# A change to a kernel

A Trainium2 kernel in Tile for eight cores. Each change is traced through the code before it is run; then its result is given, and at the end why.

## The inputs

From the reference program:

~~~python
D_MODEL = 1024
BATCH = 1
SEQ = 128
DEPTH = 2
DEC_BATCH = 1
DEC_SEQ = 1024
PAST_LEN = 256
GRID_W = 64
N_EVEN = (DEPTH + 1) // 2
N_ODD = DEPTH // 2
A_WIDTH = D_MODEL // 2
HEAD_DIM = 64
N_HEADS_A = A_WIDTH // HEAD_DIM
WIN_H_MAX = 8
WIN_W = 16
B_WIDTH = D_MODEL - A_WIDTH
POOL_WINDOWS = (2, 4, 8, 16)
N_POOL = len(POOL_WINDOWS)
POOL_GROUP = B_WIDTH // N_POOL
C_WIDTH = D_MODEL
CONV_K = 31
D_FF = 2816
FFN_CONV_K = 3
N_MOD = 6
Q_BLOCK = 128
EPS = 1e-6
NEG_INF = -1e30
kernel_name = "hybrid_natten_pool_conformer_dit_step"
_drawn_inputs = setup_float32
def setup_float32(seed: int = 0) -> dict:
    key = jax.random.key(0)
    ks = jax.random.split(key, 32)
    f32 = jnp.float32
    def nrm(k, shape, s):
        return jax.random.normal(k, shape, f32) * s
    def gain(k, shape):
        return 1.0 + 0.02 * jax.random.normal(k, shape, f32)
    D = D_MODEL
    return {
        "x_prompt": nrm(ks[0], (BATCH, SEQ, D), 1.0),
        "x_sample": nrm(ks[1], (DEC_BATCH, DEC_SEQ, D), 1.0),
        "cache_k": nrm(ks[2], (DEC_BATCH, N_EVEN, PAST_LEN, N_HEADS_A, HEAD_DIM), 1.0),
        "cache_v": nrm(ks[3], (DEC_BATCH, N_EVEN, PAST_LEN, N_HEADS_A, HEAD_DIM), 1.0),
        "c": nrm(ks[4], (DEC_BATCH, D), 1.0),
        "c_ctx": nrm(ks[5], (D,), 1.0),
        "norm_mix": gain(ks[6], (DEPTH, D)),
        "norm_ffn": gain(ks[7], (DEPTH, D)),
        "w_mod": nrm(ks[8], (DEPTH, D, N_MOD * D), 0.5 * D ** -0.5),
        "b_mod": nrm(ks[9], (DEPTH, N_MOD * D), 0.02),
        "w_in_ab": nrm(ks[10], (N_EVEN, D, 3 * A_WIDTH + B_WIDTH), D ** -0.5),
        "q_gain": gain(ks[11], (N_EVEN, HEAD_DIM)),
        "k_gain": gain(ks[12], (N_EVEN, HEAD_DIM)),
        "rpb": nrm(ks[13], (N_EVEN, N_HEADS_A, 2 * WIN_H_MAX - 1, 2 * WIN_W - 1), 0.1),
        "pool_w": nrm(ks[14], (N_EVEN, N_POOL, POOL_GROUP, POOL_GROUP), POOL_GROUP ** -0.5),
        "pool_scale": gain(ks[15], (N_EVEN, B_WIDTH)),
        "w_out_ab": nrm(ks[16], (N_EVEN, A_WIDTH + B_WIDTH, D), (A_WIDTH + B_WIDTH) ** -0.5),
        "conv_pw1": nrm(ks[17], (N_ODD, D, 2 * C_WIDTH), D ** -0.5),
        "conv_dw": nrm(ks[18], (N_ODD, CONV_K, C_WIDTH), CONV_K ** -0.5),
        "conv_dw_b": nrm(ks[19], (N_ODD, C_WIDTH), 0.02),
        "conv_ln_g": gain(ks[20], (N_ODD, C_WIDTH)),
        "conv_ln_b": nrm(ks[21], (N_ODD, C_WIDTH), 0.02),
        "conv_pw2": nrm(ks[22], (N_ODD, C_WIDTH, D), C_WIDTH ** -0.5),
        "ffn_w_in": nrm(ks[23], (DEPTH, D, 2 * D_FF), D ** -0.5),
        "ffn_conv_w": nrm(ks[24], (DEPTH, FFN_CONV_K, 2 * D_FF), FFN_CONV_K ** -0.5),
        "ffn_conv_b": nrm(ks[25], (DEPTH, 2 * D_FF), 0.02),
        "ffn_w_out": nrm(ks[26], (DEPTH, D_FF, D), D_FF ** -0.5),
    }
def setup_float32(seed=0):
    import zlib
    import numpy as np
    out = dict(_drawn_inputs(seed))
    spreads = {}
    factors = {'cache_k': 16.342,
     'cache_v': 14.204,
     'norm_mix': 2.806,
     'norm_ffn': 6.423,
     'q_gain': 8.0,
     'k_gain': 9.862,
     'rpb': 64.0,
     'pool_scale': 8.0,
     'conv_dw_b': 24.15,
     'conv_ln_g': 200.0,
     'conv_ln_b': 191.179,
     'ffn_conv_b': 7.008}
    for name, (base, spread) in spreads.items():
        noise = np.random.default_rng([zlib.crc32(name.encode()), seed]).standard_normal(out[name].shape)
        drawn = base * np.exp(spread * noise) if base else spread * noise
        out[name] = __import__('jax').numpy.asarray(drawn.astype(out[name].dtype))
    for name, factor in factors.items():
        out[name] = (out[name] * factor).astype(out[name].dtype)
    return out
def setup_inputs():
    return {k: jnp.asarray(v).astype(jnp.bfloat16) for k, v in setup_float32(0).items()}
~~~

## The kernel

This version passes the check below. Parts that the changes do not touch are left out, as marked.

~~~python
import contextlib
import ml_dtypes
import numpy as np
from concourse import bass, mybir
from concourse.expressions import smax, smin
BF = mybir.dt.bfloat16
F32 = mybir.dt.float32
A = mybir.AluOpType
AF = mybir.ActivationFunctionType
ET = mybir.EngineType
G = [list(range(8))]
EPS = 1e-6
NEG = -1e30
W = 148
WI = 146
SEGS = ((0, 0, 130), (1, 130, 148))
EDGES = (0, 129, 130, 147)
ALL = ("core_a", "core_b", "hbm")
LNEXP = "natural_log_exp_and_others"
SILU = "silu_and_others"
def input_shard_spec():
    return {
        "cache_k": (None, None, None, ALL, None),
        "cache_v": (None, None, None, ALL, None),
        "rpb": (None, ALL, None, None),
        "c": (None, ALL),
        "c_ctx": (ALL,),
        "w_mod": (None, ALL, None),
    }
def band_tables():
    tab = np.zeros((4, 128, 6, 128), np.float32)
    def window(n, w):
        m = np.zeros((n, n), np.float64)
        for t in range(n):
            lo = min(max(t - w // 2, 0), n - 1)
            hi = min(max(t - w // 2 + w - 1, 0), n - 1)
            m[lo : hi + 1, t] = 1.0 / (hi - lo + 1)
            m[t, t] -= 1.0
        return m
# ... lines 40 to 62 left out
def const_blob():
# ... lines 64 to 68 left out
    flip[0:64] = np.tile(np.eye(64)[::-1], (1, 2))
    parts = [
# ... lines 71 to 74 left out
        np.tile(np.eye(32), (4, 1)),
    ]
    return np.concatenate(parts, 1).astype(ml_dtypes.bfloat16)
def kernel(tc, ins, outs):
# ... lines 79 to 90 left out
    rpbs = nc.dram_tensor("rpb_pad", [15, 128], BF)
    def dep(inst, name, sync=True):
        cls = mybir.DependencyClass.Sync if sync else mybir.DependencyClass.NoSync
        tc.add_manual_dep(inst, name, mybir.DependencyInfo(cls, mybir.DependencyReason.DATA), reason="order")
    with contextlib.ExitStack() as es:
        P1 = es.enter_context(tc.sbuf_pool(name="persist", bufs=1))
        RING = es.enter_context(tc.sbuf_pool(name="ring", bufs=21))
        early = es.enter_context(contextlib.ExitStack())
        WK = early.enter_context(tc.sbuf_pool(name="work", bufs=3))
        psum = {}
        def psum_phase(name, **bufs):
            if "es" in psum:
                psum["es"].close()
            psum["es"] = contextlib.ExitStack()
            pool = psum["es"].enter_context(tc.psum_pool(name=name, bufs=8, reuse_waits="tile"))
            psum["pool"] = pool
            psum["bufs"] = bufs
        def mm(shape, dt=F32, tag="mm"):
            return psum["pool"].tile(shape, dt, tag=tag, name=tag, bufs=psum["bufs"][tag])
        def P(shape, dt, name, tag=None):
            return P1.tile(shape, dt, name=name, tag=tag or name)
# ... lines 112 to 118 left out
        def wload(srcs):
            t = RING.tile([128, 8, 256], BF, tag="w", name="w")
# ... lines 121 to 131 left out
            return t
        def kchunk(src2d, c0, k0=0, nk=8):
            def f(t):
                cols = slice(c0, c0 + 256) if isinstance(c0, int) else bass.ds(c0, 256)
                v = src2d[k0 * 128 : (k0 + nk) * 128, cols].rearrange("(k p) n -> p k n", p=128)
                yield t[:, 0:nk, :], v
            return wload(f)
        def mchunk(l, c0, parts=1):
            def f(t):
                v, n = t[:].rearrange("p k n -> p (k n)"), 2048 // parts
                for i in range(parts):
                    yield v[:, i * n : i * n + n], ins["w_mod"][l, :, c0 + i * n : c0 + i * n + n]
            return wload(f)
        rows = {}
        def rowset(name, n):
            t = P([n, 128], BF, "row_" + name)
            state = [0]
            def add(eng, key, ap2d):
                m = ap2d.shape[0]
                eng.dma_start(out=t[state[0] : state[0] + m, :], in_=ap2d)
                rows[key] = (name, state[0])
                state[0] += m
            return t, add
        def kp(ap):
            return ap.rearrange("l (k p) -> (l k) p", p=128)
# ... lines 157 to 170 left out
        nc.scalar.dma_start(out=cc_[:, 1:2], in_=ins["c_ctx"][:].rearrange("(p o) -> p o", o=1))
        def table(name, *after):
            i = nc.scalar.preload_act_table_set(name)
            for a in after:
                dep(i.ins, a.ins.name, sync=False)
            return i
# ... lines 177 to 210 left out
        def load(out, in_):
            smalls.append(lambda: nc.sync.dma_start(out=out, in_=in_))
        def row(add, key, ap):
            smalls.append(lambda: add(nc.sync, key, ap))
        nc.sync.dma_start(out=rpbs[:], in_=rp[:])
# ... lines 216 to 229 left out
        for l in range(2):
# ... lines 231 to 233 left out
            load(fct[l][1][4:48, :], ins["ffn_conv_b"][l].rearrange("(m p) -> m p", p=128))
        def warm(n, cols=512):
            p = mm([128, 512], tag="mm" if "mm" in psum["bufs"] else "op")
            for _ in range(n):
                nc.tensor.matmul(p[:, 0:cols], ones128, ones[:, 0:cols], start=True, stop=True)
        warm(8)
        pars = {}
        def transpose_rows(name, t):
            n = t.shape[0]
            p = mm([128, n], BF, tag="mm" if "mm" in psum["bufs"] else "tp")
            nc.tensor.transpose(p[:], t[:], ident[0:n, 0:n])
            par = P([128, n], F32, "par_" + name)
            nc.vector.tensor_copy(par[:], p[:])
            pars[name] = par
        def pcol(key, i=0, n=1):
            name, r = rows[key]
            return pars[name][:, r + i : r + i + n]
# ... lines 251 to 262 left out
        def modmm(ps, i0, t, n=16):
            for m in range(n):
                nc.tensor.matmul(
                    ps[:, i0 + m, :],
                    t[:, m // 2, (m % 2) * 128 : (m % 2) * 128 + 128],
                    sc[:],
                    start=True,
                    stop=True,
                )
        def modsum(dst, every, bias, between=lambda: None):
            n = dst.shape[1]
            nc.vector.tensor_reduce(
                out=dst.rearrange("p j t -> p (j t)"),
                in_=every[:].rearrange("p r j t -> p (j t) r"),
                axis=mybir.AxisListType.X,
                op=A.add,
            )
            between()
            nc.vector.tensor_tensor(out=dst, in0=dst, in1=bias.unsqueeze(2).broadcast_to([128, n, 2]), op=A.add)
        def coll(dst, src, **kw):
            with tc.collective(replica_groups=G, shared_outs=[dst], sems=1) as cc:
                inc = cc.remote_dma_broadcast_einops(dst, src, remote_sem=cc.sems[0], **kw)
                cc.wait_inc(cc.sems[0], inc, acquire=[dst])
        def gather(dst, src, pat):
            coll(dst[:], src[:], repeat=pat)
        def a2a(dst, src):
            coll(dst[:], src[:], rearrange="R p S f -> S p R f")
        mod = [P([128, 48, 2], F32, "mod0"), P([128, 48, 2], F32, "mod1")]
        def winc(part):
            return [kchunk(ins["w_in_ab"][0], part * 512 + c * 256) for c in range(2)]
# ... lines 293 to 311 left out
        sqs = [WK.tile([128, 2, W], BF, tag="sq2", name="sq2", bufs=4) for _ in range(4)]
# ... lines 313 to 321 left out
        def rsq(dst, src, e=eps):
            n = src.shape[-1]
            t = WK.tile([128, 296], F32, tag="lnv", name="lnv", bufs=2)
            tv = t[:, 0:n]
            nc.scalar.activation(tv, src, AF.Ln, bias=e[:])
            return nc.scalar.activation(dst, tv, AF.Exp, scale=-0.5)
# ... lines 328 to 331 left out
        def xnorm(k2, eng):
            eng.tensor_tensor(
                out=xr[:, 2 * k2 : 2 * k2 + 2, :],
                in0=x0[:, 2 * k2 : 2 * k2 + 2, :],
                in1=rs0[:].unsqueeze(1).broadcast_to([128, 2, W]),
                op=A.mult,
            )
# ... lines 339 to 350 left out
        edge = P([128, 4], F32, "edge")
# ... lines 352 to 354 left out
        def mod_scale(l, chunk, gname, name):
            t = P([128, 8, 2], F32, name)
            g = pcol(gname, 8 * l, 8).unsqueeze(2).broadcast_to([128, 8, 2])
            nc.vector.scalar_tensor_tensor(
                out=t[:], in0=mod[l][:, 8 * chunk : 8 * chunk + 8, :], scalar=1.0, in1=g, op0=A.add, op1=A.mult
            )
            return t
# ... lines 362 to 364 left out
        hf = P([128, 8, W], F32, "hf", tag="Bf")
        def ctx_bc(t, k0):
            return t[:, k0 : k0 + 8, 1:2].broadcast_to([128, 8, 17])
        cx = slice(130, 147)
# ... lines 369 to 372 left out
        for t, src in (
            (band, c_band[bass.ds(gpid, 1)].rearrange("o p b n -> (o p) b n")),
            (edge, c_edge[bass.ds(gpid, 1), :].partition_broadcast(128)),
            (emask, c_em[bass.ds(gpid, 1), :]),
        ):
# ... lines 378 to 401 left out
        kg = P([128, 1], F32, "kg")
        def proj(chunks, hs, mids=None):
            ps = [mm([128, 2, WI]) for _ in range(2)]
            n = len(hs) * 8
# ... lines 406 to 420 left out
        def head_sq(ps):
            sq = WK.tile([128, 2, WI], BF, tag="qsq", name="qsq", bufs=4)
            nc.scalar.activation(sq[:], ps[:], AF.Square)
            return sq
        def head_scale(sq):
            s2 = mm([128, 2 * WI])
            nc.tensor.matmul(s2[:], blk, sq[:].rearrange("p j w -> p (j w)"), start=True, stop=True)
            rr = WK.tile([128, 2, WI], F32, tag="qr", name="qr", bufs=3)
            r = rr[:].rearrange("p j w -> p (j w)")
            rsq(r, s2[:], eps64)
            return rr
        def slots(t, pair, e):
            return t[:, 4 * pair : 4 * pair + 4, :].rearrange("p (t e) w -> p t e w", e=2)[:, :, e, :]
        def k_out(pair, ps, rr):
            for e in range(2):
                o = 64 * e
                w = nc.vector.scalar_tensor_tensor(
                    out=slots(sndk, pair, e),
                    in0=ps[o : o + 64],
                    scalar=kg[o : o + 64],
                    in1=rr[o : o + 64],
                    op0=A.mult,
                    op1=A.mult,
                )
            return w
        qf = [WK.tile([128, 2, WI], F32, tag="qf", name="qf", bufs=2) for _ in range(2)]
        def q_scale(pair, ps, rr):
            nc.vector.scalar_tensor_tensor(out=qf[pair][:], in0=ps[:], scalar=qg[:], in1=rr[:], op0=A.mult, op1=A.mult)
        def q_hi(pair, copy):
            for e in range(2):
                o = 64 * e
                copy[e](slots(sndq, pair, e)[o : o + 64], qf[pair][o : o + 64])
        def q_lo(pair):
            for e in range(2):
                o, u = 64 * e, 64 - 64 * e
                w = nc.vector.tensor_tensor(
                    out=slots(sndq, pair, e)[u : u + 64],
                    in0=qf[pair][o : o + 64],
                    in1=slots(sndq, pair, e)[o : o + 64],
                    op=A.subtract,
                )
            return w
        def one(w, hs, mids=None):
            ps = mm([128, 2, WI])
            n = len(hs) * 8
# ... lines 466 to 487 left out
        def k_fin():
            krr = [head_scale(q) for q in ksq]
            for pair in range(2):
                k_out(pair, kps[pair], krr[pair])
        def q_fin(pair, ps, sq):
            q_scale(pair, ps, head_scale(sq))
            q_hi(pair, (nc.gpsimd.tensor_copy, nc.scalar.copy if pair else nc.gpsimd.tensor_copy))
            if pair:
                bias(1, 0)
                bias(1, 1)
            return q_lo(pair)
        def bias(i, e):
            pm, j0, n = pms[i]
            p = slice(64 * e, 64 * e + 64)
            nc.scalar.copy(mbig[p, j0 + e : j0 + e + n, :], pm[p, 0:n, :])
# ... lines 503 to 530 left out
        for pair, ps in enumerate(vps):
# ... lines 532 to 536 left out
        for pair, ps in enumerate(pps):
            pt = WK.tile([128, 2, WI], BF, tag="pt", name="pt", bufs=2)
# ... lines 539 to 570 left out
        def woutchunk(c0):
            def f(t):
                v = ins["w_out_ab"][0, :, c0 : c0 + 256].rearrange("(w k p) n -> w p k n", w=2, p=64)
                yield t[0:64, :, :], v[0]
                yield t[64:128, :, :], v[1]
            return wload(f)
# ... lines 577 to 579 left out
        dep(kdup.ins, snd_w[0].ins.name, sync=False)
# ... lines 581 to 591 left out
        def blk_info(c):
            if c == 8:
                return None, 0, 0, 0, 128
            s0 = min(max(2 * c - 4, 0), 8) // 2
            interior = 2 <= c <= 5
            nk = 576 if interior else 512
            j0 = 0 if interior else 2 * s0 - 2 * c + 7
            return interior, s0, nk, j0, nk + 256
# ... lines 600 to 616 left out
        def rowmax(c, sp):
            nmx = WK.tile([128, 1], F32, tag="nmx", name="nmx")
            nc.vector.tensor_reduce(
                out=nmx[:], in_=sp[:, 0 : blk_info(c)[4]], axis=mybir.AxisListType.X, op=A.max, negate=True
            )
            return nmx
        def expo(c, sp, nmx):
            tot = blk_info(c)[4]
            pe = WK.tile([128, 832], BF, tag="pe", name="pe")
            nc.scalar.activation(pe[:, 0:tot], sp[:, 0:tot], AF.Exp, bias=nmx[:])
            return pe
        def pieces(c):
            interior, s0, nk, jb, tot = blk_info(c)
            if c == 8:
                return [(0, 128, vt[:, 8, 64:192])]
            out = [(i * 128, 128, vt[:, s0 + i, 64:192]) for i in range(4)]
            out += [(nk + 128 * t, 128, vcr[:, t, :]) for t in range(2)]
            if interior:
                out.append((512, 64, vt[0:64, s0 + 4, 64:192]))
            return out
        def transposes(c, pe):
            pc = pieces(c)
            n = len(pc)
            tp = mm([128, 7, 128], BF, "tp")
            for i, (o, m, _) in enumerate(pc):
                nc.tensor.transpose(tp[:, i, :], pe[:, o : o + 128], ident)
            return tp, n
        def spread(a, copy):
            tp, n = a
            pT = WK.tile([128, 7, 128], BF, tag="pT", name="pT", bufs=3)
            copy(pT[:, 0:n, :], tp[:, 0:n, :])
            return pT
        def weighted(c, pT, op):
            pc = pieces(c)
            for i, (o, m, v) in enumerate(pc):
                nc.tensor.matmul(op, v, pT[0:m, i, :], start=(i == 0), stop=(i == len(pc) - 1))
        def finish(op, dst):
            k = op.shape[1]
            ln = WK.tile([128, 2, 128], F32, tag="dln", name="dln", bufs=2)
            nc.scalar.activation(ln[64:128, 0:k], op[64:128], AF.Ln)
            den = WK.tile([64, 2, 128], F32, tag="den", name="den", bufs=2)
            nc.scalar.activation(den[:, 0:k], ln[64:128, 0:k], AF.Exp, scale=-1.0)
            o, r = op[0:64], den[:, 0:k]
            if dst.shape[-1] == 16:
                o = o.rearrange("p k (r c) -> p (k r) c", c=16)
                r = r.rearrange("p k (r c) -> p (k r) c", c=16)
            return nc.vector.tensor_tensor(out=dst, in0=o, in1=r, op=A.mult)
# ... lines 664 to 677 left out
        def values(c0, c1, copy):
            p = mm([128, 4, 128], BF, "tp")
            for b in range(c0, c1):
                src = rcvv[:, b, 0:128] if b < 8 else vp[:].rearrange("p r c -> p (r c)")
                nc.tensor.transpose(p[:, b - c0, :], src, ident)
            copy(vt[:, c0:c1, 0:128], p[:, 0 : c1 - c0, :])
# ... lines 684 to 693 left out
        def diag(m):
            return nc.gpsimd.tensor_tensor(
                out=dg[:, m],
                in0=i4.unsqueeze(1).broadcast_to([128, 32, 32]),
                in1=wp[:, m].rearrange("p g i -> p (g i)").unsqueeze(2).broadcast_to([128, 32, 32]),
                op=A.mult,
            )
# ... lines 701 to 763 left out
        WK = es.enter_context(tc.sbuf_pool(name="work2", bufs=1))
        def halos(t):
            w = [
                nc.vector.tensor_copy(t[:, 1:8, 130:131], t[:, 0:7, 146:147]),
                nc.vector.tensor_copy(t[:, 0:7, 147:148], t[:, 1:8, 131:132]),
                nc.vector.tensor_copy(t[:, 0:7, 129:130], t[:, 1:8, 1:2]),
                nc.vector.tensor_copy(t[:, 1:8, 0:1], t[:, 0:7, 128:129]),
            ]
            gates.extend(i.ins.name for i in w)
        pre0 = [kchunk(ins["ffn_w_in"][0], c + 256 * j) for j in range(4) for c in (0, 2816)]
        assert not smalls
        halos(snd2)
# ... lines 776 to 782 left out
        for j in range(3):
            warm(2)
            modmm(psb1, 16 * j, wm1[j])
        mineb1 = P([128, 48, 2], F32, "mineb1")
# ... lines 787 to 789 left out
        for l in range(2):
# ... lines 791 to 793 left out
            nc.tensor.transpose(p0[:, 128:176], fct[l][1][:], ident[0:48, 0:48])
            nc.scalar.copy(ft[:], p0[:])
            fcw.append(ft)
        warm(4)
        modsum(mod[0][:, 16:48, :], everyb, pcol("b_mod0", 16, 32))
        A0f = mod_scale(0, 4, "norm_ffn", "A0f")
        class Norm:
            def __init__(self, Asc, l, bchunk, lo, hi, masked, name):
                self.A, self.lo, self.hi, self.n = Asc, lo, hi, hi - lo
                self.l, self.bc, self.masked, self.name = l, bchunk, masked, name
                self.Bf = P([128, 8, W], F32, "Bf_" + name, tag="Bf")
                for ty, s0, s1 in SEGS:
                    s0, s1 = max(s0, lo), min(s1, hi)
                    nc.gpsimd.tensor_copy(
                        self.Bf[:, :, s0:s1],
                        mod[l][:, 8 * bchunk : 8 * bchunk + 8, ty : ty + 1].broadcast_to([128, 8, s1 - s0]),
                    )
                if masked:
                    for i, c in enumerate(EDGES):
                        nc.gpsimd.tensor_scalar(
                            out=self.Bf[:, :, c : c + 1],
                            in0=self.Bf[:, :, c : c + 1],
                            scalar1=edge[:, i : i + 1],
                            scalar2=None,
                            op0=A.mult,
                        )
                self.xA = P([128, 8, W], F32, "xA_" + name, tag="xA")
                self.ss = None
                self.sq = []
            def feed(self, x, k):
                lo, hi, n = self.lo, self.hi, self.n
                if self.ss is None:
                    self.ss = mm([128, W])
                    if self.masked:
                        nc.tensor.matmul(self.ss[:, 0:n], ones[0:1, 0:128], emask[0:1, lo:hi], start=True, stop=False)
                sq = WK.tile([128, W], BF, tag="sqn", name="sqn", bufs=4)
                nc.scalar.activation(sq[:, 0:n], x[:, k, lo:hi], AF.Square, scale=1.0 / 32)
                for ty, s0, s1 in SEGS:
                    s0, s1 = max(s0, lo), min(s1, hi)
                    dst, src, a = self.xA[:, k, s0:s1], x[:, k, s0:s1], self.A[:, k, ty : ty + 1]
                    if ty == (k + 1) % 2:
                        nc.scalar.activation(dst, src, AF.Identity, scale=a)
                    else:
                        nc.gpsimd.tensor_scalar(out=dst, in0=src, scalar1=a, scalar2=None, op0=A.mult)
                self.sq.append((k, sq))
            def stat(self, keep):
                while len(self.sq) > keep:
                    k, sq = self.sq.pop(0)
                    nc.tensor.matmul(
                        self.ss[:, 0 : self.n], ones128, sq[:, 0 : self.n],
                        start=(k == 0 and not self.masked), stop=(k == 7),
                    )
            def finish(self):
                lo, hi, n = self.lo, self.hi, self.n
                self.stat(0)
                rs = P([128, W], F32, "rs_" + self.name, tag="rs")
                self.last = rsq(rs[:, 0:n], self.ss[:, 0:n])
                h = P([128, 8, W], BF, "h_" + self.name, tag="h")
                for k0, k1 in ((0, 1), (1, 2), (6, 8), (2, 4), (4, 6)):
                    e = nc.gpsimd if k0 == 6 else nc.vector
                    sl = slice(k0, k1)
                    e.tensor_tensor(
                        out=self.xA[:, sl, lo:hi],
                        in0=self.xA[:, sl, lo:hi],
                        in1=rs[:, 0:n].unsqueeze(1).broadcast_to([128, k1 - k0, n]),
                        op=A.mult,
                    )
                    w = e.tensor_tensor(
                        out=h[:, sl, lo:hi], in0=self.xA[:, sl, lo:hi], in1=self.Bf[:, sl, lo:hi], op=A.add
                    )
                    if k0 == 6:
                        self.pool_w = w
                warm(6)
                return h
        def residual(dst, x, ps, m, l, chunk, plo, phi):
            for ty, s0, s1 in SEGS:
                s0, s1 = max(s0, plo), min(s1, phi)
                w = nc.vector.scalar_tensor_tensor(
                    out=dst[:, m, s0:s1],
                    in0=ps[:, s0 - plo : s1 - plo],
                    scalar=mod[l][:, 8 * chunk + m, ty : ty + 1],
                    in1=x[:, m, s0:s1],
                    op0=A.mult,
                    op1=A.add,
                )
            return w
        def group_mm(tiles, h, lo, hi, outer):
            ps = [mm([128, hi - lo]) for _ in tiles]
            order = [(k, i) for k in range(8) for i in range(len(tiles))]
            if not outer:
                order = [(k, i) for i in range(len(tiles)) for k in range(8)]
            for k, i in order:
                w, c = tiles[i]
                nc.tensor.matmul(ps[i][:], w[:, k, c : c + 128], h[:, k, lo:hi], start=(k == 0), stop=(k == 7))
            return ps
        n_f0 = Norm(A0f, 0, 3, 0, W, True, "f0")
        x1 = P([128, 8, W], F32, "x1", tag="xb")
        for m in range(8):
            (ps,) = group_mm([(woutc[m // 2], (m % 2) * 128)], rcv2, 0, W, False)
            x1_w = residual(x1, x0, ps, m, 0, 2, 0, W)
            n_f0.feed(x1, m)
            n_f0.stat(2)
        def ffn(l, h, name, after, pre=()):
            pre = list(pre)
            fw = fcw[l]
            table(SILU, after)
            gt = P([128, 22, WI], BF, "gt_" + name, tag="gt")
            def gate_tile(mt, pa, pg):
                cv = []
                for half, ps in ((0, pa), (1, pg)):
                    ch = half * 22 + mt
                    t = WK.tile([128, WI], BF, tag=f"cv{half}", name="cv", bufs=6)
                    nc.scalar.activation(
                        t[:], ps[:, 1:147], AF.Identity, bias=fw[:, 132 + ch : 133 + ch], scale=fw[:, 44 + ch : 45 + ch]
                    )
                    nc.vector.scalar_tensor_tensor(
                        out=t[:], in0=ps[:, 0:146], scalar=fw[:, ch : ch + 1], in1=t[:], op0=A.mult, op1=A.add
                    )
                    nc.vector.scalar_tensor_tensor(
                        out=t[:], in0=ps[:, 2:148], scalar=fw[:, 88 + ch : 89 + ch], in1=t[:], op0=A.mult, op1=A.add
                    )
                    cv.append(t)
                sl = WK.tile([128, WI], BF, tag="sl", name="sl", bufs=5)
                i = nc.scalar.activation(sl[:], cv[0][:], AF.Silu)
                e = nc.vector if mt == 21 else nc.gpsimd
                e.tensor_tensor(out=gt[:, mt, :], in0=sl[:], in1=cv[1][:], op=A.mult)
                return i
            for j in range(11):
                wa = pre.pop(0) if pre else kchunk(ins["ffn_w_in"][l], j * 256)
                wg = pre.pop(0) if pre else kchunk(ins["ffn_w_in"][l], 2816 + j * 256)
                if j == 0:
                    ps = group_mm([(wa, 0), (wg, 0), (wa, 128), (wg, 128)], h, 0, W, True)
                    gate_tile(0, ps[0], ps[1])
                    gate_tile(1, ps[2], ps[3])
                else:
                    for sub in range(2):
                        ps = group_mm([(wa, sub * 128), (wg, sub * 128)], h, 0, W, False)
                        last = gate_tile(2 * j + sub, ps[0], ps[1])
            table(LNEXP, last)
            for mc in range(4):
                ws = [kchunk(ins["ffn_w_out"][l], mc * 256, kb, min(8, 22 - kb)) for kb in (0, 8, 16)]
                for sub in range(2):
                    ps = mm([128, WI])
                    for k in range(22):
                        nc.tensor.matmul(
                            ps[:],
                            ws[k // 8][:, k % 8, sub * 128 : sub * 128 + 128],
                            gt[:, k, :],
                            start=(k == 0),
                            stop=(k == 21),
                        )
                    yield 2 * mc + sub, ps
        h = n_f0.finish()
        GR = ((0, 3), (3, 6), (6, 8))
        Gs = P([128, 8, 212], BF, "Gs", tag="snd1")
        sx_, hx = [], []
        for i, (tag, (m0, m1)) in enumerate(zip(("rcv1", "rcv2", "mbig"), GR)):
            n = (m1 - m0) * 48 + (32 if i == 0 else 0)
            sx_.append(P([128, n], BF, f"sx{i}"))
            hx.append(P([128, 10, n], BF, f"hx{i}", tag=tag))
        Bg = WK.tile([128, 8, 4, 206], BF, name="Bg", tag="Bg")
        every1 = P([128, 8, 48, 2], F32, "every1", tag="xs_in")
        for t in [x[:, 0:10:9, :] for x in hx] + [Gs[:, :, 208:212]]:
            dep(nc.gpsimd.memset(t, 0.0).ins, n_f0.pool_w.ins.name, sync=False)
        cC = es.enter_context(contextlib.ExitStack())
        cc = cC.enter_context(
# ... lines 960 to 964 left out
        cc.wait_inc(cc.sems[0], inc, acquire=[every1[:]])
        modsum(mod[1][:], every1, pcol("b_mod1", 0, 48))
        A1m = mod_scale(1, 1, "norm_mix", "A1m")
        A1f = mod_scale(1, 4, "norm_ffn", "A1f")
        n_m1 = Norm(A1m, 1, 0, 1, 147, False, "m1")
        for m in range(5, 8):
            dep(diag(m).ins, n_f0.pool_w.ins.name, sync=False)
        x2 = P([128, 8, W], F32, "x2", tag="xa")
        for m, ps in ffn(0, h, "f0", n_f0.last, pre0):
            x2_w = residual(x2, x1, ps, m, 0, 5, 1, 147)
            n_m1.feed(x2, m)
            n_m1.stat(1)
        xe = sx_[0][:, 144:176].rearrange("p (m e) -> p m e", e=4)
        nc.vector.tensor_copy(xe[:, :, 0:2], x2[:, :, 1:132:130])
        nc.vector.tensor_copy(xe[:, :, 2:4], x2[:, :, 128:147:18])
        wa1, wg1 = [], []
        for c in range(4):
            wa1.append(kchunk(ins["conv_pw1"][0], c * 256))
            wg1.append(kchunk(ins["conv_pw1"][0], 1024 + c * 256))
        h1 = n_m1.finish()
        table(SILU, n_m1.last)
        def glu(m, pa, pg):
            th = WK.tile([128, WI], F32, tag="th", name="th", bufs=2)
            t = nc.scalar.activation(th[:], pg[:], AF.Tanh, scale=0.5)
            for d0, s0, n in ((16, 0, 128), (176, 130, 16)):
                w = nc.vector.scalar_tensor_tensor(
                    out=Gs[:, m, d0 : d0 + n], in0=th[:, s0 : s0 + n], scalar=1.0, in1=pa[:, s0 : s0 + n],
                    op0=A.add, op1=A.mult,
                )
            return t, w
        def send(i):
            m0, m1 = GR[i]
            v = sx_[i][:, 0 : (m1 - m0) * 48].rearrange("p (m t e) -> p m t e", t=3, e=16)
            for j, c in enumerate((16, 128, 176)):
                w = nc.vector.tensor_copy(v[:, :, j, :], Gs[:, m0:m1, c : c + 16])
            inc = cc.remote_dma_broadcast_einops(
                hx[i][:, 1:9, :], sx_[i][:], remote_sem=cc.sems[1 + i], repeat="R p f -> S p R f"
            )
            return inc, w
        def receive(i, inc):
            cc.wait_inc(cc.sems[1 + i], inc, acquire=[hx[i][:]])
            m0, m1 = GR[i]
            for off, js, c, st in ((0, slice(1, 3), 0, 160), (2, slice(0, 3, 2), 144, 48)):
                v = hx[i][:, bass.ds(vpid + off, 1), 0 : (m1 - m0) * 48]
                v = v.rearrange("p o (m t e) -> p (o m) t e", t=3, e=16)
                d = Gs[:, m0:m1, c : c + 16]
                dst = bass.AP(d.tensor, d.offset, [d.ap[0], d.ap[1], [st, 2], [1, 16]])
                nc.vector.tensor_copy(dst, v[:, :, js, :])
        dve, act, pool = nc.vector.tensor_copy, nc.scalar.copy, nc.gpsimd.tensor_copy
        todo = [[(j // 4, j % 4) for j in range(16)] for _ in GR]
        def shifts(i, pat):
            m0, m1 = GR[i]
            for ch in pat:
                g, t = todo[i].pop(0)
                q = (g + t) % 4
                e = {"d": dve, "a": act, "p": pool}[ch]
                e(Bg[32 * q : 32 * q + 32, m0:m1, g, :], Gs[32 * g : 32 * g + 32, m0:m1, t : t + 206])
        ordered2 = es.enter_context(contextlib.ExitStack())
        ordered2.enter_context(tc.manual_schedule(engines={ET.Activation, ET.DVE, ET.Pool}))
        ps = group_mm([(wa1[0], 0), (wg1[0], 0), (wa1[0], 128), (wg1[0], 128)], h1, 1, 147, True)
        glu(0, ps[0], ps[1])
        glu(1, ps[2], ps[3])
        wp2 = [kchunk(ins["conv_pw2"][0], c * 256) for c in range(2)]
        def pw1(m):
            o = (m % 2) * 128
            ps = group_mm([(wa1[m // 2], o), (wg1[m // 2], o)], h1, 1, 147, False)
            return glu(m, ps[0], ps[1])
        pw1(2)
        inc0, w = send(0)
        gates.append(w.ins.name)
        wp2.append(kchunk(ins["conv_pw2"][0], 512))
        pw1(3)
# ... lines 1037 to 1042 left out
        pw1(6)
        shifts(0, "add")
        t_w, _ = pw1(7)
        inc2, w = send(2)
        gates.append(w.ins.name)
        wp2.append(kchunk(ins["conv_pw2"][0], 768))
        pre1 = [kchunk(ins["ffn_w_in"][1], c + 256 * j) for j in range(3) for c in (0, 2816)]
        shifts(0, "aadd")
        table(LNEXP, t_w)
        receive(1, inc1)
        shifts(1, "dpdadpddpddadpdd")
# ... lines 1054 to 1060 left out
        def lnsum(m):
            for d, x in ((mu, xcv), (ssq, sq8)):
                nc.tensor.matmul(
                    d, ones128, x[:, m, :], start=(m == 0 and d is mu), stop=(m == 7), skip_group_check=True
                )
# ... lines 1066 to 1068 left out
        n_f1 = Norm(A1f, 1, 3, 0, W, True, "f1")
# ... lines 1070 to 1108 left out
        last = rsq(rv[:], rv[:])
        table(SILU, last)
        cen = WK.tile([128, 8, W], F32, name="cen", tag="Bg")
# ... lines 1112 to 1114 left out
        def center(k2):
            kk2 = slice(2 * k2, 2 * k2 + 2)
            e = nc.gpsimd if k2 >= 2 else nc.vector
            e.tensor_tensor(
                out=cen[:, kk2, :],
                in0=xcv[:, kk2, :],
                in1=mus[:].unsqueeze(1).broadcast_to([128, 2, W]),
                op=A.subtract,
            )
        def normed(k2):
            for k in (2 * k2, 2 * k2 + 1):
                nc.vector.scalar_tensor_tensor(
                    out=cb_[:, k, :], in0=cen[:, k, :], scalar=pcol("ln_g", k), in1=rv[:], op0=A.mult, op1=A.mult
                )
        for k2 in range(4):
            center(k2)
        normed(0)
        nc.vector.tensor_tensor(
            out=cb_[:, 0:2, :], in0=cb_[:, 0:2, :], in1=lnb[:, 0:2].unsqueeze(2).broadcast_to([128, 2, W]), op=A.add
        )
        nc.scalar.activation(hc[:, 0:2, :], cb_[:, 0:2, :], AF.Silu)
        for k2 in range(1, 4):
            normed(k2)
            for k in (2 * k2, 2 * k2 + 1):
                last = nc.scalar.activation(hc[:, k, :], cb_[:, k, :], AF.Silu, bias=pcol("ln_b", k))
        table(LNEXP, last)
        ordered2.close()
        x3 = P([128, 8, W], F32, "x3", tag="xb")
        for m0 in (0, 4):
            tiles = [(wp2[m // 2], (m % 2) * 128) for m in range(m0, m0 + 4)]
            for m, ps in zip(range(m0, m0 + 4), group_mm(tiles, hc, 0, W, m0 == 0)):
                residual(x3, x2, ps, m, 1, 2, 0, W)
                n_f1.feed(x3, m)
            n_f1.stat(4 if m0 == 0 else 0)
        h = n_f1.finish()
        xo = P([128, 8, W], BF, "xo", tag="rcv2")
        xoc = P([128, 8, 16], BF, "xoc")
        chunks = {1: (0, 2), 3: (2, 4), 5: (4, 6), 6: (6, 7), 7: (7, 8)}
        alls, allc = {}, {}
        fours = WK.tile([32, 4, 8, 128], BF, name="allc", tag="Bg")
        last_c = P([16, 8, 128], BF, "allc7", tag="snd2")
        for i, (m, tag) in enumerate(((1, "snd1"), (3, "rcv1"), (5, "xA"), (6, "Bf"), (7, "hl"))):
            n = chunks[m][1] - chunks[m][0]
            alls[m] = P([128, 8, n * 128], BF, f"alls{m}", tag=tag)
            allc[m] = fours[0 : 16 * n, i] if m < 7 else last_c[:]
        cc = es.enter_context(
            tc.collective(
# ... lines 1162 to 1165 left out
        def emit(m):
            c0 = max(a for a, b in chunks.values() if a <= m)
            if m == c0:
                emit.s = WK.tile([128, 256], BF, tag="fin_s", name="fin_s", bufs=3)
# ... lines 1170 to 1178 left out
            fin_c = WK.tile([32, 128], BF, tag="fin_c", name="fin_c", bufs=3)
# ... lines 1180 to 1190 left out
        def store(m, c0, n, sem, inc):
            cc.wait_inc(sem, inc, acquire=[alls[m][:], allc[m]])
            f0, f1 = c0 * 128, (m + 1) * 128
            nc.sync.dma_start(out=outs[1][0, :, f0:f1].rearrange("(r p) f -> p r f", p=128), in_=alls[m][:])
            for i in range(n):
                nc.sync.dma_start(
                    out=outs[0][0, :, f0 + i * 128 : f0 + i * 128 + 128].rearrange("(r c) f -> c r f", c=16),
                    in_=allc[m][16 * i : 16 * i + 16],
                )
        for i in range(2):
            w = nc.sync.dma_start(out=outs[2 + i][0, 0], in_=kvall[:, :, 64 * i : 64 * i + 64])
            dep(w.ins, n_f1.last.ins.name)
        for m, ps in ffn(1, h, "f1", n_f1.last, pre1):
            residual(xo, x3, ps, m, 1, 5, 1, 147)
            nc.vector.tensor_copy(xoc[:, m, :], xo[:, m, 131:147])
            if m:
                emit(m - 1)
        emit(7)
        emit_late.pop()()
        psum["es"].close()
~~~

## The check

Each version is built for the chip and then run in the instruction-level simulator with its race detector on. The run must end, and the outputs must be finite and agree with the reference within bounds. A version can fail by a data race, a semaphore race, a deadlock, NaN or inf, wrong values, a read of memory that it has not written, or a refusal by the build. The simulator fills memory that was never written with NaN and refuses most reads of bytes that still belong to an earlier tile. Tile gives a tile its slot at its first write; tiles of one tag take their slots in the order in which the code first writes them, while other ready work may be reordered; a deadlock over slots is found when the kernel is built.

## Change 1, to the kernel above

~~~diff
--- before.py
+++ after.py
@@ -797,11 +797,15 @@
         warm(4)
         modsum(mod[0][:, 16:48, :], everyb, pcol("b_mod0", 16, 32))
         A0f = mod_scale(0, 4, "norm_ffn", "A0f")
+        msk = P([128, W], BF, "msk")
+        nc.vector.memset(msk[:], 1.0)
+        for i, c in enumerate(EDGES):
+            nc.vector.tensor_copy(msk[:, c : c + 1], edge[:, i : i + 1])
         class Norm:
             def __init__(self, Asc, l, bchunk, lo, hi, masked, name):
                 self.A, self.lo, self.hi, self.n = Asc, lo, hi, hi - lo
                 self.l, self.bc, self.masked, self.name = l, bchunk, masked, name
-                self.Bf = P([128, 8, W], F32, "Bf_" + name, tag="Bf")
+                self.Bf = P([128, 8, W], BF, "Bf_" + name, tag="Bf")
                 for ty, s0, s1 in SEGS:
                     s0, s1 = max(s0, lo), min(s1, hi)
                     nc.gpsimd.tensor_copy(
@@ -817,12 +821,15 @@
                             scalar2=None,
                             op0=A.mult,
                         )
-                self.xA = P([128, 8, W], F32, "xA_" + name, tag="xA")
                 self.ss = None
                 self.sq = []
             def feed(self, x, k):
                 lo, hi, n = self.lo, self.hi, self.n
                 if self.ss is None:
+                    self.xA = P([128, 8, W + 2], BF, "xA_" + self.name, tag="xA")
+                    nc.gpsimd.tensor_copy(
+                        self.xA[:, :, hi : hi + 2], mod[self.l][:, 8 * self.bc : 8 * self.bc + 8, :]
+                    )
                     self.ss = mm([128, W])
                     if self.masked:
                         nc.tensor.matmul(self.ss[:, 0:n], ones[0:1, 0:128], emask[0:1, lo:hi], start=True, stop=False)
@@ -831,10 +838,11 @@
                 for ty, s0, s1 in SEGS:
                     s0, s1 = max(s0, lo), min(s1, hi)
                     dst, src, a = self.xA[:, k, s0:s1], x[:, k, s0:s1], self.A[:, k, ty : ty + 1]
-                    if ty == (k + 1) % 2:
+                    if k < 6 and ty == (k + 1) % 2:
                         nc.scalar.activation(dst, src, AF.Identity, scale=a)
                     else:
-                        nc.gpsimd.tensor_scalar(out=dst, in0=src, scalar1=a, scalar2=None, op0=A.mult)
+                        e = nc.vector if k == 7 else nc.gpsimd
+                        e.tensor_scalar(out=dst, in0=src, scalar1=a, scalar2=None, op0=A.mult)
                 self.sq.append((k, sq))
             def stat(self, keep):
                 while len(self.sq) > keep:
@@ -843,27 +851,44 @@
                         self.ss[:, 0 : self.n], ones128, sq[:, 0 : self.n],
                         start=(k == 0 and not self.masked), stop=(k == 7),
                     )
+            def first(self, tiles):
+                n = self.n
+                self.tiles = [mm([128, n + 2]) for _ in tiles]
+                for k in range(8):
+                    if k in (2, 4):
+                        self.stat(1 if k == 2 else 0)
+                    for ps, (w, c) in zip(self.tiles, tiles):
+                        nc.tensor.matmul(
+                            ps[:], w[:, k, c : c + 128], self.xA[:, k, self.lo : self.hi + 2],
+                            start=(k == 0), stop=(k == 7),
+                        )
             def finish(self):
                 lo, hi, n = self.lo, self.hi, self.n
-                self.stat(0)
                 rs = P([128, W], F32, "rs_" + self.name, tag="rs")
                 self.last = rsq(rs[:, 0:n], self.ss[:, 0:n])
                 h = P([128, 8, W], BF, "h_" + self.name, tag="h")
-                for k0, k1 in ((0, 1), (1, 2), (6, 8), (2, 4), (4, 6)):
+                for k0, k1 in ((6, 8), (0, 1), (1, 2), (2, 4), (4, 6)):
                     e = nc.gpsimd if k0 == 6 else nc.vector
                     sl = slice(k0, k1)
+                    xn = h[:, sl, lo:hi]
                     e.tensor_tensor(
-                        out=self.xA[:, sl, lo:hi],
-                        in0=self.xA[:, sl, lo:hi],
-                        in1=rs[:, 0:n].unsqueeze(1).broadcast_to([128, k1 - k0, n]),
-                        op=A.mult,
+                        out=xn, in0=self.xA[:, sl, lo:hi],
+                        in1=rs[:, 0:n].unsqueeze(1).broadcast_to([128, k1 - k0, n]), op=A.mult,
                     )
-                    w = e.tensor_tensor(
-                        out=h[:, sl, lo:hi], in0=self.xA[:, sl, lo:hi], in1=self.Bf[:, sl, lo:hi], op=A.add
-                    )
+                    w = e.tensor_tensor(out=xn, in0=xn, in1=self.Bf[:, sl, lo:hi], op=A.add)
                     if k0 == 6:
                         self.pool_w = w
-                warm(6)
+                for ps in self.tiles:
+                    nc.vector.tensor_tensor(out=ps[:, 0:n], in0=ps[:, 0:n], in1=rs[:, 0:n], op=A.mult)
+                    for ty, s0, s1 in SEGS:
+                        s0, s1 = max(s0, lo), min(s1, hi)
+                        v, b = ps[:, s0 - lo : s1 - lo], ps[:, n + ty : n + ty + 1]
+                        if self.masked:
+                            nc.vector.scalar_tensor_tensor(
+                                out=v, in0=msk[:, s0:s1], scalar=b, in1=v, op0=A.mult, op1=A.add
+                            )
+                        else:
+                            nc.vector.tensor_scalar(out=v, in0=v, scalar1=b, scalar2=None, op0=A.add)
                 return h
         def residual(dst, x, ps, m, l, chunk, plo, phi):
             for ty, s0, s1 in SEGS:
@@ -893,10 +918,12 @@
             x1_w = residual(x1, x0, ps, m, 0, 2, 0, W)
             n_f0.feed(x1, m)
             n_f0.stat(2)
-        def ffn(l, h, name, after, pre=()):
+        def quad(wa, wg):
+            return [(wa, 0), (wg, 0), (wa, 128), (wg, 128)]
+        def ffn(l, h, name, n_, pre):
             pre = list(pre)
             fw = fcw[l]
-            table(SILU, after)
+            table(SILU, n_.last)
             gt = P([128, 22, WI], BF, "gt_" + name, tag="gt")
             def gate_tile(mt, pa, pg):
                 cv = []
@@ -922,12 +949,17 @@
                 wa = pre.pop(0) if pre else kchunk(ins["ffn_w_in"][l], j * 256)
                 wg = pre.pop(0) if pre else kchunk(ins["ffn_w_in"][l], 2816 + j * 256)
                 if j == 0:
-                    ps = group_mm([(wa, 0), (wg, 0), (wa, 128), (wg, 128)], h, 0, W, True)
+                    ps = n_.tiles
                     gate_tile(0, ps[0], ps[1])
                     gate_tile(1, ps[2], ps[3])
                 else:
+                    p4 = group_mm(quad(wa, wg), h, 0, W, True) if j == 1 else None
                     for sub in range(2):
-                        ps = group_mm([(wa, sub * 128), (wg, sub * 128)], h, 0, W, False)
+                        ps = (
+                            p4[2 * sub : 2 * sub + 2]
+                            if p4
+                            else group_mm([(wa, sub * 128), (wg, sub * 128)], h, 0, W, False)
+                        )
                         last = gate_tile(2 * j + sub, ps[0], ps[1])
             table(LNEXP, last)
             for mc in range(4):
@@ -943,6 +975,7 @@
                             stop=(k == 21),
                         )
                     yield 2 * mc + sub, ps
+        n_f0.first(quad(*pre0[0:2]))
         h = n_f0.finish()
         GR = ((0, 3), (3, 6), (6, 8))
         Gs = P([128, 8, 212], BF, "Gs", tag="snd1")
@@ -970,7 +1003,7 @@
         for m in range(5, 8):
             dep(diag(m).ins, n_f0.pool_w.ins.name, sync=False)
         x2 = P([128, 8, W], F32, "x2", tag="xa")
-        for m, ps in ffn(0, h, "f0", n_f0.last, pre0):
+        for m, ps in ffn(0, h, "f0", n_f0, pre0):
             x2_w = residual(x2, x1, ps, m, 0, 5, 1, 147)
             n_m1.feed(x2, m)
             n_m1.stat(1)
@@ -981,11 +1014,12 @@
         for c in range(4):
             wa1.append(kchunk(ins["conv_pw1"][0], c * 256))
             wg1.append(kchunk(ins["conv_pw1"][0], 1024 + c * 256))
+        n_m1.first(quad(wa1[0], wg1[0]))
         h1 = n_m1.finish()
         table(SILU, n_m1.last)
         def glu(m, pa, pg):
             th = WK.tile([128, WI], F32, tag="th", name="th", bufs=2)
-            t = nc.scalar.activation(th[:], pg[:], AF.Tanh, scale=0.5)
+            t = nc.scalar.activation(th[:], pg[:, 0:WI], AF.Tanh, scale=0.5)
             for d0, s0, n in ((16, 0, 128), (176, 130, 16)):
                 w = nc.vector.scalar_tensor_tensor(
                     out=Gs[:, m, d0 : d0 + n], in0=th[:, s0 : s0 + n], scalar=1.0, in1=pa[:, s0 : s0 + n],
@@ -1021,13 +1055,18 @@
                 e(Bg[32 * q : 32 * q + 32, m0:m1, g, :], Gs[32 * g : 32 * g + 32, m0:m1, t : t + 206])
         ordered2 = es.enter_context(contextlib.ExitStack())
         ordered2.enter_context(tc.manual_schedule(engines={ET.Activation, ET.DVE, ET.Pool}))
-        ps = group_mm([(wa1[0], 0), (wg1[0], 0), (wa1[0], 128), (wg1[0], 128)], h1, 1, 147, True)
+        p4 = group_mm(quad(wa1[1], wg1[1]), h1, 1, 147, True)
+        ps = n_m1.tiles
         glu(0, ps[0], ps[1])
         glu(1, ps[2], ps[3])
         wp2 = [kchunk(ins["conv_pw2"][0], c * 256) for c in range(2)]
         def pw1(m):
             o = (m % 2) * 128
-            ps = group_mm([(wa1[m // 2], o), (wg1[m // 2], o)], h1, 1, 147, False)
+            ps = (
+                p4[2 * m - 4 : 2 * m - 2]
+                if m < 4
+                else group_mm([(wa1[m // 2], o), (wg1[m // 2], o)], h1, 1, 147, False)
+            )
             return glu(m, ps[0], ps[1])
         pw1(2)
         inc0, w = send(0)
@@ -1145,7 +1184,8 @@
             for m, ps in zip(range(m0, m0 + 4), group_mm(tiles, hc, 0, W, m0 == 0)):
                 residual(x3, x2, ps, m, 1, 2, 0, W)
                 n_f1.feed(x3, m)
-            n_f1.stat(4 if m0 == 0 else 0)
+            n_f1.stat(4 if m0 == 0 else 2)
+        n_f1.first(quad(*pre1[0:2]))
         h = n_f1.finish()
         xo = P([128, 8, W], BF, "xo", tag="rcv2")
         xoc = P([128, 8, 16], BF, "xoc")
@@ -1200,7 +1240,7 @@
         for i in range(2):
             w = nc.sync.dma_start(out=outs[2 + i][0, 0], in_=kvall[:, :, 64 * i : 64 * i + 64])
             dep(w.ins, n_f1.last.ins.name)
-        for m, ps in ffn(1, h, "f1", n_f1.last, pre1):
+        for m, ps in ffn(1, h, "f1", n_f1, pre1):
             residual(xo, x3, ps, m, 1, 5, 1, 147)
             nc.vector.tensor_copy(xoc[:, m, :], xo[:, m, 131:147])
             if m:
~~~

### Trace

1. Hunks in order.
 - New `msk` [128,148] BF in persist: a memset, then four one-column copies from `edge`.
 - `Bf` becomes BF.
 - `xA` moves into `feed`, becomes BF [128,8,150], and two columns from `mod` are put at `hi:hi+2`.
 - `feed` assigns k=6 to Pool and k=7 to DVE for both segments.
 - New `first` takes four `mm` tiles of n+2 columns and interleaves `stat`.
 - `finish` loses `stat(0)` and `warm(6)`, writes through `h`, and corrects the four PSUM tiles by `rs` and a bias column.
 - `ffn` takes the Norm. Its j=0 uses `n_.tiles`, and its j=1 uses four tiles at once.
 - `first` is called for f0, m1 and f1. `glu` slices `pg`. `p4` feeds `pw1(2)` and `pw1(3)`. The second f1 `stat` keeps 2.

2. Is the algebra the same? Before, h = xA·rs + Bf, then W^T h. Now `first` computes W^T xA in columns 0..n-1 and W^T b in columns n and n+1. The DVE then forms v·rs + mask·b. `rs` depends on the column only, so it factors out of the contraction. `Bf` was the shift of chunk `bc` per segment type, times `edge` at columns 0, 129, 130 and 147. `msk` is 1 elsewhere and `edge[:, i]` at those columns. The added columns come from `mod[self.l][:, 8*self.bc : 8*self.bc+8, :]`, [128,8,2], type 0 then type 1, matching `n + ty`. The result is equal up to rounding.

3. Are the ranges right? For f0 and f1, lo=0, hi=148 and n=148. The copy fills 148:150 of 150, and the matmul reads 0:150 into a 150-wide tile (600 B, one bank). For m1, lo=1, hi=147 and n=146. The copy fills 147:149, and the matmul reads 1:149, which is 148 columns into a 148-wide tile. Feed writes 1:130 and 130:147, so every column read is written and column 149 is never read. The correction covers tile columns 0:129 and 129:146, with bias at 146 and 147, outside both ranges. The `rs` multiply stops at n, so bias columns stay unscaled. This closes at `ps[:, n + ty : n + ty + 1]`.

4. Who writes each new source before its first read? `mod[0]` chunk 3 is 24:32, inside `modsum(mod[0][:, 16:48, :]...)`. `mod[1]` is filled whole by `modsum(mod[1][:], every1, ...)` before n_m1 is fed. `edge` comes from the list of loads that includes `c_edge`. The masked constructor already consumed those same values.

5. Are operands legal? `tensor_tensor(out=ps, in0=ps, in1=rs)` has one PSUM tensor input and an fp32 output. The masked `scalar_tensor_tensor` has `msk` in SBUF, `v` in PSUM and a PSUM pointer scalar. The Trainium skill, in its PSUM page, limits VectorE to one PSUM tensor input, does not count pointer scalars, and wants 4-byte writes. The unmasked `tensor_scalar` has one tensor input. Pool's new copy and its `h` operations are all in SBUF. The matmul pairs bf16 weights with bf16 `xA`. All SBUF inputs start at partition 0, so no quadrant mismatch arises.

6. Does `ss` still complete? f0: `stat(2)` after m=7 leaves 6 and 7. `first` calls `stat(1)` at k=2, popping 6, and `stat(0)` at k=4, popping 7 with stop. m1: `stat(1)` leaves 7, the k=2 call does nothing, and the k=4 call pops 7. f1: after the first four feeds `stat(4)` pops none. After eight, `stat(2)` pops 0..5, and `first` pops 6 and 7. So `finish` reads a closed sum in every case. The accumulation groups interleave in separate banks, since PSUM tiles pad to a bank, so no `start` clears another group's bits.

7. Can `sqn` with `bufs=4` lock? In f1 the squares for k=4..7 need those of 0..3 released. Their statistic matmuls depend only on squares 0..3 and `ss`. Squares 6 and 7 take slots whose readers are stats 2 and 3, already ahead of `first`. The leftover stats read no result of `first`.

8. How many `mm` slots must coexist? Within `first`, `ss` plus four tiles, five. The `mm` count of each phase is on lines left out. The printed pool has `bufs=8`. The old j=0 group proves only four at once, so a count of exactly four would lock: the fourth tile would need `ss`, whose last statistic comes at k=4. The printed lines show no such count.

9. Does `p4` add a cycle? Four corrected tiles may be held while four more are requested. In `ffn` the two `gate_tile` calls release the old four and need only `rs` and DVE/ACT work, none of `p4`. In the manual region `p4` runs on PE, which is not in `engines={ET.Activation, ET.DVE, ET.Pool}`. ACT and DVE do `glu(0)` and `glu(1)` first, which read only `n_m1.tiles`. The PE wait is satisfied by them.

10. Are indices into `p4` right? `quad` gives a0, g0, a128, g128. `pw1(2)` takes 0:2 and `pw1(3)` takes 2:4, that is `wa1[1]`/`wg1[1]` at 0 and 128, as before. In ffn j=1, sub 0 takes 0:2 and sub 1 takes 2:4. `pre0[0:2]` and `pre1[0:2]` are column 0 and column 2816 of j=0. The generator still pops both, so j=1 gets the next pair. `gate_tile` reads 0:146, 1:147 and 2:148, never the bias columns of the 150-wide tile. `glu` cuts `pg[:, 0:WI]`, and its `pa` slices end at 146.

11. Does the tag move reuse a live slot? `xA` tiles are first written in order f0, m1, f1, then `alls[5]`. Each earlier one is last read by `first` and by `finish`. Those readers do not depend on the next tile: m1's first write comes in the ffn(0) output loop, after f0's `h` exists. `alls[5]` needs 4096 B, `xA` now 2400, so by the printed tiles of this tag the slot shrinks from 4736. `Bf` keeps its fp32 size through `hf`. `msk` adds 296 B before padding, so growth is nil or tiny.

12. Do neighbours and removed parts lose an order? `warm(6)` touched only its own tile and carried no dependence used elsewhere. `pool_w` is still set at k0=6, on Pool. The two writes of `h` are a dependent pair in one tile. A matmul on `h` depends on the second. PSUM correction by DVE and later ACT reads share a tile, so Tile orders them. `table(SILU, n_.last)` receives the same instruction as before.

13. Could rounding break the bounds? `xA` was rounded only at `h`. Now `xA`, the normalised value and `Bf` each round to bf16. That is a few bf16 roundings on values already fed to bf16 matmuls, while the PSUM path adds in fp32. At masked edges `emask` still enters `ss`, giving the same `rs`.

14. Weighing: no fault follows from printed lines. The remaining risks are the hidden `mm` count in `first` and slight extra rounding. The riskiest new access is the in-place PSUM correction with its bias column, and it closes at `mm([128, n + 2])` with the copy into `self.xA[:, :, hi : hi + 2]`. The forecast is that this version passes.

Verdict before the run: it passes the check (chance of passing: 83 in 100).

### Result

The version passed the check.

## Why change 1 passed

A near version deadlocked:

~~~text
concourse.bass_interp.DeadlockException: Deadlock detected!
Tile xcv_2594 (needed by I-2641, InstActivation from kernel.py::1126) is waiting for a slot of tag 'xA' of pool 'persist' (bufs=1); all of that tag's slots are held by xA_f1_2606.
Tile w_3624 (needed by I-3625, InstDMACopy from kernel.py::123) is waiting for a slot of tag 'w' (without tag= or offset=, a tile's tag is its name) of pool 'ring' (bufs=21); all of that tag's slots are held by w_2408, w_2410, w_2420, w_2537, w_2539, w_2541, w_2543, w_2545, w_2547, w_2549, w_3312, w_3314, w_3374, w_3376, w_3436, w_3438, w_3498, w_3500, w_3560, w_3562, w_3622.
[cut]
~~~

From that version to this one:

~~~diff
--- before.py
+++ after.py
@@ -822,6 +822,4 @@
                             op0=A.mult,
                         )
-                self.xA = P([128, 8, W + 2], BF, "xA_" + name, tag="xA")
-                nc.gpsimd.tensor_copy(self.xA[:, :, hi : hi + 2], mod[l][:, 8 * bchunk : 8 * bchunk + 8, :])
                 self.ss = None
                 self.sq = []
@@ -829,4 +827,8 @@
                 lo, hi, n = self.lo, self.hi, self.n
                 if self.ss is None:
+                    self.xA = P([128, 8, W + 2], BF, "xA_" + self.name, tag="xA")
+                    nc.gpsimd.tensor_copy(
+                        self.xA[:, :, hi : hi + 2], mod[self.l][:, 8 * self.bc : 8 * self.bc + 8, :]
+                    )
                     self.ss = mm([128, W])
                     if self.masked:
~~~

The place most likely to break is the one slot of tag `xA` in `persist` (bufs=1). The message shows that `xcv` also uses this tag. The rule that decides the case is Tile's own, seen in the message and the settled slot behaviour: a tile takes its slot at its first write, and a later tile waits until the holder's readers are done.

In the near version the copy into `self.xA[:, :, hi : hi + 2]` stood in `__init__`. `n_f1 = Norm(A1f, 1, 3, 0, W, True, "f1")` runs before the activation that first writes `xcv`, so `xA_f1` took the slot there. It is freed only after f1's `first` and `finish`. Those need `x3`, hence `hc`, `cen` and `xcv`: a cycle, reported as `xcv_2594` waiting on `xA_f1_2606`. The full `w` ring is likely a consequence, as later weights queue behind the stalled work.

Here the allocation and copy stand under `if self.ss is None:` in `feed`. For f1 the first feed comes after `ordered2.close()`, and `x3` there depends on `center` having read `xcv`. The kernel before the change called `P(...)` for `xA` in the constructor safely, because that call wrote nothing and the first write was already in `feed`. The near fault gives no program, so no chip is reached.

The trace in hindsight. The forecast was right, but step 11, which decided the slot question, closed it on an incomplete list. "`xA` tiles are first written in order f0, m1, f1, then `alls[5]`" is false: the order is `xr0`, f0, m1, `xcv`, f1, `alls[5]`. `xcv`'s allocation is left out. The trace never weighed the constructor against the first feed. Its "the slot shrinks from 4736" also leaves out `xr0`, F32 [128, 8, W] on the same tag, which keeps the slot at 4736. Step 9's "which read only `n_m1.tiles`" is too narrow as worded: `glu` also reads `th`, but `th` is its own work tile, made from those same tiles, so the step's conclusion stands. Step 8 rested on the left-out `mm` count, and the pass settles that the slots sufficed; it settles step 13's rounding doubt for this check only.

To carry over. When a change adds a write to a tile at construction or moves its first write, list every tile of that tag, and check that in a one-slot tag the first write does not precede another tile whose result this tile's last reader needs.
